# Two-part transformer block with attention, convolution, linear attention and expert layer

A Trainium2 kernel in Tile, and a series of changes to it. Each change is traced through the code, then its result is given.

The residual stream `xT` stays on chip, in one arena whose words `al` and `fr` hand out and take back, and semaphores are generated from the tracked reads and writes of those words. Weights are loaded by SP into staging buffers, and the scalar and vector engines split them into float16 high and low parts, from which `mm3` forms each product with three matmuls. The attention loop visits 32 pairs of token tile and head: `scores` fills a pair of PSUM banks, `expo` writes probabilities to one of four `b_p` buffers, and an iteration later `ptrans` and `pv` transpose them and multiply by the values into `banks[6]`. Between these steps the generator `gemms` advances the convolution branch, which inside the loop accumulates in `banks[7]` and ends by adding its output to `xT`. `attn_norm` normalises finished tiles, and `proj` adds their projection to `xT` and sums the squares into `rst` for the next norm.

## The inputs

The reference program's inputs, by name, type and shape:

~~~text
x: float32 [1, 512, 1024]
c: float32 [1, 1024]
ctx: float32 [1, 256, 1024]
c_ctx: float32 [1024]
w_ada: float32 [1, 1024, 9216]
b_ada: float32 [1, 9216]
norm_ffn1: float32 [1, 1024]
w_ffn1_in: float32 [1, 1024, 5632]
w_ffn1_out: float32 [1, 2816, 1024]
norm_mix: float32 [1, 1024]
w_mix_in: float32 [1, 1024, 2304]
q_norm: float32 [1, 64]
k_norm: float32 [1, 64]
conv_w: float32 [1, 3, 512]
attn_out_norm: float32 [1, 512]
conv_out_norm: float32 [1, 512]
w_mix_out: float32 [1, 1024, 1024]
norm_ffn2: float32 [1, 1024]
w_ffn2_in: float32 [1, 1024, 5632]
w_ffn2_out: float32 [1, 2816, 1024]
final_norm: float32 [1024]
c_2: float32 [1, 1024]
ctx_2: float32 [1, 256, 1024]
c_ctx_2: float32 [1024]
w_mod_2: float32 [1, 1024, 6144]
b_mod_2: float32 [1, 6144]
norm1_w_2: float32 [1, 1024]
norm2_w_2: float32 [1, 1024]
w_in_2: float32 [1, 1024, 3616]
ret_decay_f_2: float32 [1, 4]
ret_decay_b_2: float32 [1, 4]
gla_gk_up_f_2: float32 [1, 16, 256]
gla_gk_bias_f_2: float32 [1, 256]
gla_gk_up_b_2: float32 [1, 16, 256]
gla_gk_bias_b_2: float32 [1, 256]
w_out_2: float32 [1, 1024, 1024]
peer_w_q_2: float32 [1, 1024, 2048]
peer_k1_2: float32 [1, 8, 128, 128]
peer_k2_2: float32 [1, 8, 128, 128]
peer_down_2: float32 [1, 16384, 1024]
peer_up_2: float32 [1, 16384, 1024]
norm_f_w_2: float32 [1024]
~~~

## The kernel

This version passes the check below. Parts that the changes do not touch are left out, as marked.

~~~python
from contextlib import ExitStack
import numpy as np
import concourse.bass as bass
import concourse.tile as tile
from concourse import mybir
F32 = mybir.dt.float32
F16 = mybir.dt.float16
U32 = mybir.dt.uint32
I32 = mybir.dt.int32
AF = mybir.ActivationFunctionType
ALU = mybir.AluOpType
AX = mybir.AxisListType.X
MUL, ADD, SUB = ALU.mult, ALU.add, ALU.subtract
P = 128
D = 1024
KT = 8
T = 512
NT = 4
TC = 256
DFF = 2816
NJ = 22
EPS = 1e-6
NEG = -3.0e38
WS = 64.0
AS = 0.125
US = 4.0
GS = 16.0
GW = 32768.0
EX = 32
NPRE, NRES, LEAD = 48, 2, 14
TAIL = 8
NSPM = 4
NUP, NROW = 8, 6
NTR, GF = 12, 42
PRE = (4, 2, 2)
def constants():
# ... lines 37 to 55 left out
    def rope(nf):
        inv = (f(10000.0) ** (-np.arange(nf, dtype=f) / f(nf))).astype(f)
        ang = np.concatenate([row[:, None] * inv, col[:, None] * inv], 1).astype(f)
        return [a.reshape(NT, P, 2 * nf).transpose(1, 0, 2).reshape(P, -1).astype(f) for a in (np.cos(ang), np.sin(ang))]
# ... lines 60 to 62 left out
    for k, v in c.items():
        off[k] = (o, v.shape[1])
        o += v.shape[1]
        arrs.append(v)
    return np.ascontiguousarray(np.concatenate(arrs, 1)), off
class Stop(Exception):
    pass
class Rot:
    def __init__(self, items):
        self.items, self.i = items, 0
    def __call__(self):
        r = self.items[self.i % len(self.items)]
        self.i += 1
        return r
def shp(ap, shape):
    if len(shape) == 1:
        return ap
    names = "abcde"[:len(shape)]
    return ap.rearrange(f"p ({' '.join(names)}) -> p {' '.join(names)}", **dict(zip(names, shape)))
class Buf:
    def __init__(self, ap, off, n):
        self.ap, self.off, self.n = ap, off, n
    def f(self, *shape, at=0):
        n = int(np.prod(shape))
        assert at + n <= self.n
        return shp(self.ap[:, at:at + n], shape)
    def h(self, *shape, at=0):
        n = int(np.prod(shape))
        assert at % 2 == 0 and n % 2 == 0 and at + n <= 2 * self.n
        return shp(self.ap[:, at // 2:(at + n) // 2].bitcast(F16), shape)
    def u(self, *shape, at=0):
        n = int(np.prod(shape))
        return shp(self.ap[:, at:at + n].bitcast(U32), shape)
NARENA = 51900
def build(tc, A, cst, coff, out, stop=None, dbg=None):
# ... lines 98 to 100 left out
    sb = es.enter_context(tc.tile_pool(name="sb", bufs=1))
    psp = es.enter_context(tc.tile_pool(name="psp", bufs=1, space=bass.MemoryType.PSUM))
    drp = es.enter_context(tc.tile_pool(name="drp", bufs=1, space=bass.MemoryType.DRAM))
    es.enter_context(tc.manual_schedule())
    es.enter_context(nc.allow_non_contiguous_dma(reason="strided weight tiles"))
    V, S, G, PE, SP = nc.vector, nc.scalar, nc.gpsimd, nc.tensor, nc.sync
    arena = sb.tile([P, NARENA], F32, name="arena")
    holes = [(0, NARENA)]
    def al(n, top=False):
        n = -(-n // 8) * 8
        for i in (range(len(holes) - 1, -1, -1) if top else range(len(holes))):
            o, m = holes[i]
            if m >= n:
# ... lines 114 to 119 left out
                if holes[i][1] == 0:
                    holes.pop(i)
                return b
        raise MemoryError(f"arena: {n} wanted, {holes}")
    def fr(*bs):
        for b in bs:
            holes.append((b.off, b.n))
        holes.sort()
        i = 0
        while i + 1 < len(holes):
            if holes[i][0] + holes[i][1] == holes[i + 1][0]:
                holes[i] = (holes[i][0], holes[i][1] + holes[i + 1][1])
                holes.pop(i + 1)
            else:
                i += 1
    def room(n):
        return any(m >= n for _, m in holes)
    banks = [psp.tile([P, 512], F32, name=f"bank{i}") for i in range(8)]
    def checkpoint(name, ap):
        if dbg is not None and name in dbg:
            n = ap.shape[1:]
            o = dbg[name][:ap.shape[0], :int(np.prod(n))]
            if len(n) > 1:
                o = shp(o, tuple(n))
            G.dma_start(o, ap)
        if stop == name:
            raise Stop
    def mm(o, l, r, start=True, stop=True):
        PE.matmul(o, l, r, start=start, stop=stop)
    def tr(o, i):
        PE.transpose(o, i, (ident if i.dtype == F32 else ident16)[:i.shape[0], :i.shape[0]])
    def mm3(o, ws, xs, first=True, last=True):
        n = len(ws)
        for k in range(n):
            (wh, wl), (xh, xl) = ws[k], xs[k]
            mm(o, wh, xh, first and k == 0, False)
            mm(o, wh, xl, False, False)
            mm(o, wl, xh, False, last and k == n - 1)
    def act(o, i, f=AF.Copy, **kw):
        S.activation(o, i, f, **kw)
    flip = [0]
    def copy(o, i):
        flip[0] ^= 1
        if flip[0]:
            act(o, i)
        else:
            V.tensor_copy(o, i)
    def stt(o, a, s, b, op0, op1):
        V.scalar_tensor_tensor(o, a, s, b, op0=op0, op1=op1)
    def tt(o, a, b, op, e=None):
        (e or V).tensor_tensor(o, a, b, op=op)
    def tsc(o, a, s, op, s2=None, op2=None, e=None):
        if op2 is None:
            (e or V).tensor_scalar(o, a, s, None, op0=op)
        else:
            (e or V).tensor_scalar(o, a, s, s2, op0=op, op1=op2)
    W4 = {k: v[0] for k, v in A.items() if len(v.shape) == 4}
    W = {k: (v[0] if len(v.shape) == 3 and v.shape[0] == 1 else v) for k, v in A.items()}
    def cdma(o, key, eng=None):
        a, n = coff[key]
        (eng or S).dma_start(o, cst[:, a:a + n])
    NSTG, NSPL = 2, 5
    stg_free = [al(2048) for _ in range(NSTG)]
    raw_free = []
    spl_free = [al(2048) for _ in range(NSPL)]
    q_load, q_raw, q_split = [], [], []
    staged, ready = {}, {}
    def pump_load():
        while q_load and stg_free:
            key, fn = q_load.pop(0)
            staged[key] = stg_free.pop(0)
            fn(staged[key])
            q_split.append(key)
    def pump_raw():
        while q_raw and raw_free:
            key, fn = q_raw.pop(0)
            staged[key] = raw_free.pop(0)
            fn(staged[key])
    info = {}
    ops = []
    def pump_start():
        pump_load()
        if ops or not (q_split and spl_free):
            return
        key = q_split.pop(0)
        b, s = staged.pop(key), spl_free.pop(0)
        m, sc_ = info[key]
        raw, hi, lo = b.f(m), s.h(m), s.h(m, at=s.n)
        cs = [slice(c, min(c + 1024, m)) for c in range(0, m, 1024)]
        ops.extend((True, lambda c=c: act(hi[:, c], raw[:, c], scale=sc_)) for c in cs)
        ops.extend((False, lambda c=c: stt(lo[:, c], raw[:, c], sc_, hi[:, c], MUL, SUB)) for c in cs)
        def fin():
            ready[key] = s
            stg_free.append(b)
            pump_load()
        ops.append((False, fin))
    def pump_one():
        pump_start()
        if ops:
            ops.pop(0)[1]()
            if len(ops) == 1:
                ops.pop(0)[1]()
    def pump_hi():
        pump_start()
        while ops and ops[0][0]:
            ops.pop(0)[1]()
    def pump_lo():
        while ops:
            ops.pop(0)[1]()
    def pump_split(n=99):
        pump_start()
        while n > 0 and ops:
            pump_lo()
            n -= 1
            if n:
                pump_start()
    def need(key):
        while key not in ready:
            before = len(ready)
            pump_split(1)
            assert len(ready) > before, (key, q_split[:3], len(spl_free), len(stg_free), list(staged))
        return ready[key]
    def need_raw(key):
        pump_raw()
        return staged[key]
    def done_raw(key):
        raw_free.append(staged.pop(key))
        pump_raw()
    def done(key):
        spl_free.append(ready.pop(key))
    def ring(lst, n, size=2048):
        while len(lst) > n:
            fr(lst.pop())
        while len(lst) < n:
            lst.append(al(size))
    def wload(key, w, r0, nk, c0, ncol, scale=WS):
        src = w[r0:r0 + nk * P, c0:c0 + ncol].rearrange("(k p) c -> p k c", p=P)
        info[key] = (nk * ncol, scale)
        q_load.append((key, lambda b: SP.dma_start(b.f(nk, ncol), src)))
    def rload(key, eng):
        kind, c, h = key
        src = W["w_ada" if kind == "ada" else "w_mod_2"][512 * h:512 * h + 512, 512 * c:512 * c + 512]
        q_raw.append((key, lambda b: eng.dma_start(b.f(4, 512), src.rearrange("(k p) c -> p k c", p=P))))
    def wk(b, nk, ncol, c0, n=P):
        h, l = b.h(nk, ncol), b.h(nk, ncol, at=2048)
        return [(h[:, k, c0:c0 + n], l[:, k, c0:c0 + n]) for k in range(nk)]
    small = lambda n: al(n).f(n)
    ident, ones, iota = small(P), small(P), small(P)
    ident16 = al(64).h(P)
# ... lines 269 to 271 left out
    tmps = [b.f(512) for b in tmpb]
    tmp = Rot(tmps)
    m3 = mods.rearrange("p (n j) -> p n j", j=2)
    m23 = mods2.rearrange("p (n j) -> p n j", j=2)
# ... lines 276 to 280 left out
    def vrow(t, name, ap, n):
        S.dma_start(rows[t][r[t]:r[t] + n, :], ap)
        vi[name] = 128 * t + r[t]
        r[t] += n
    r8 = lambda ap: ap.rearrange("(r p) -> r p", p=P)
    r8b = lambda ap: ap.rearrange("o (r p) -> (o r) p", p=P)
    cdma(ident, "ident")
    vrow(0, "c", r8b(A["c"]), 8)
# ... lines 289 to 306 left out
    for c in (2, 0, 1, 3):
        if c == 3:
            pump_load()
            SP.dma_start(ctok, A["ctx"][0].rearrange("(a p) d -> p a d", p=P))
        for h in range(2):
# ... lines 312 to 325 left out
    for t in range(2):
        tr(banks[t][:, 0:P], rows[t])
        V.tensor_copy(vec[:, P * t:P * t + P], banks[t][:, 0:P])
    col = lambda name, n=0: vec[:, vi[name] + n:vi[name] + n + 1]
    cols = lambda name, n: vec[:, vi[name]:vi[name] + n]
    scv = sc.rearrange("p (k j) -> p k j", j=4)
    act(sc.rearrange("p (k j) -> p j k", j=4), vec[:, 0:32].rearrange("p (j k) -> p j k", j=4), AF.Silu)
    XA, XB, XC = slice(0, 256), slice(256, 512), slice(512, 768)
    def ssq(r_, src, first):
        if first:
            act(r_, src, AF.Square)
        else:
            t = tmp()[:, :src.shape[-1]]
            act(t, src, AF.Square)
            tt(r_, r_, t, ADD)
    def rstd(r_, n, bank):
        b = bank[:, :r_.shape[-1]]
        mm(b, ones, r_)
        act(r_, b, AF.Sqrt, bias=eps, scale=1.0 / n)
        V.reciprocal(r_, r_)
    def split(src, hi, lo, add=0.0):
        if isinstance(add, float):
            act(hi, src)
            tt(lo, src, hi, SUB)
        else:
            act(hi, src, AF.Identity, bias=add)
            stt(lo, src, add, hi, ADD, SUB)
    def coef(mc, g, m, i_sc, j):
        stt(mcv[:, mc, :], m[:, 8 * i_sc:8 * i_sc + 8, j], 1.0, cols(g, 8), ADD, MUL)
    def modnorm_g(src, r_, mc, m, i_sh, j, hi, lo):
        late = None
        for k in range(KT):
            t = tmp()[:, :src.shape[-1]]
            add = m[:, 8 * i_sh + k, j:j + 1]
            stt(t, src[:, k], mcv[:, mc, k:k + 1], r_, MUL, MUL)
            act(hi[:, k], t, AF.Identity, bias=add)
            if late:
                late()
            late = lambda k=k, t=t, add=add: stt(lo[:, k], t, add, hi[:, k], ADD, SUB)
            yield
        late()
    def modnorm(*args):
        for _ in modnorm_g(*args):
            pass
    def modnorm_x(cs, *args):
        return modnorm_g(xT[:, :, cs], rst[:, cs], *args, hx[0][:, :, cs], hx[1][:, :, cs])
    def step(g, n=1):
        for _ in range(n):
            if next(g, 1):
                return
    def drain(g):
        for _ in g:
            pass
    def norm_mod(src, N, bank, r_, g, m, i_sh, i_sc, j, dst, mc):
        for k in range(KT):
            ssq(r_, src[:, k, :], k == 0)
        rstd(r_, D, bank)
        coef(mc, g, m, i_sc, j)
        modnorm(src, r_, mc, m, i_sh, j, *dst)
    def hpair(b, n):
        return b.h(KT, n), b.h(KT, n, at=KT * n)
# ... lines 387 to 390 left out
    def to_features(tok, dst, bk=bk):
        for k in range(0, KT, 2):
            b = bk()
            for kk in range(2):
                for a in range(2):
                    tr(b[:, 256 * kk + P * a:256 * kk + P * a + P], tok[:, a, P * (k + kk):P * (k + kk) + P])
            copy(dst[:, k:k + 2], b.rearrange("p (a b) -> p a b", a=2))
# ... lines 398 to 407 left out
    def mods_of(kind):
        return (m3, vi["b_ada"]) if kind == "ada" else (m23, vi["b_mod"])
# ... lines 410 to 423 left out
    def mods_fin(kind, c, na):
        m, bias = mods_of(kind)
        d = m[:, 4 * c:4 * c + 4, 0:na]
        for j in range(na):
            bank = banks[6 + j]
            for q in range(4):
                tr(bank[:, P * q:P * q + P], macc[j][:, P * q:P * q + P])
            V.tensor_reduce(d[:, :, j], bank.rearrange("p (n c) -> p n c", n=4), axis=AX, op=ADD)
        tt(d, d, vec[:, bias + 4 * c:bias + 4 * c + 4].unsqueeze(2).to_broadcast([P, 4, na]), ADD)
    def mhook():
        if pend:
            mods_fin(*pend.pop())
        if items and items[0] in staged:
            mods_half(items.pop(0))
# ... lines 438 to 481 left out
    def kouter(jobs, mid=None):
        for k in range(KT):
            if k == 4 and mid:
                mid()
            for o, w, x in jobs:
                (wh, wl), (xh, xl) = w[k], x[k]
                mm(o, wh, xh, k == 0, False)
                mm(o, wh, xl, False, False)
                mm(o, wl, xh, False, k == KT - 1)
    def ffn(tag, ctx, hook, mid=None):
        N = 768 if ctx else 512
        acts = []
        sets = Rot([(banks[0], banks[1], banks[2]), (banks[3], banks[4], banks[5])])
        C = hk(hc) if ctx else None
        for ch in range(11):
# ... lines 497 to 502 left out
            for jj in range(2):
                b0, b1, b2 = bs[jj]
                for g in range(2):
# ... lines 506 to 509 left out
                    if jj == 1:
                        done((tag, ch, g))
                acts.append(al(N))
                a = acts[-1]
                ah, al_ = a.h(N), a.h(N, at=N)
                t1 = tmp()
                act(t1, b0, AF.Silu, scale=1.0 / WS)
                stt(t1, b1, AS / WS, t1, MUL, MUL)
                split(t1, ah[:, 0:512], al_[:, 0:512])
                if ctx:
                    t2 = tmp()[:, 0:256]
                    act(t2, b2[:, 0:256], AF.Silu, scale=1.0 / WS)
                    stt(t2, b2[:, 256:512], AS / WS, t2, MUL, MUL)
# ... lines 523 to 525 left out
                pump_split(1)
        return acts
    def ffn_out(tag, acts, ctx, gx, gc, hook, post, more=None, stat=None):
        stat = stat or (lambda cs: rstd(rst[:, cs], D, banks[7]))
        N = 768 if ctx else 512
        sets = Rot([(banks[0], banks[1]), (banks[2], banks[3])])
        A_ = [(a.h(N), a.h(N, at=N)) for a in acts]
        part = lambda hh, cs: [(h[:, cs], l[:, cs]) for h, l in A_[11 * hh:11 * hh + 11]]
        X_ = slice(0, 512)
        def evac(n, cs, b):
            x_, g = (cT[:, n], gc) if cs is XC else (xT[:, n, cs], gx)
            stt(x_, b, g[:, n:n + 1], x_, MUL, ADD)
            ssq(rst[:, cs], x_, n == 0)
            if more:
                more(n, cs)
# ... lines 541 to 556 left out
        prev = None
        for i, cs in enumerate(([XC] if ctx else []) + [XA, XB]):
            b = banks[4 + i][:, 0:256]
            for hh in range(2):
                mm3(b, ws[hh], part(hh, cs), hh == 0, hh == 1)
                if hh == 0 and prev is not None:
                    stat(prev)
            evac(n, cs, b)
            if prev is not None:
                post(prev)
            prev = cs
        for hh in range(2):
            done((tag, n, hh))
        fr(*acts)
    acts = ffn("f1", True, mhook)
    coef(0, "norm_mix", m3, 4, 0)
    coef(1, "norm_mix", m3, 4, 1)
# ... lines 574 to 591 left out
    def mix_norm(cs):
        if cs is XC:
            while pend:
                mods_fin(*pend.pop())
            modnorm(cT, rst[:, XC], 1, m3, 3, 1, *hc)
        else:
            drain(modnorm_x(cs, 0, m3, 3, 0))
    HG = 0.5 / (WS * AS)
    tsc(mcv[:, 2:4, :], m3[:, 16:24, :].rearrange("p k j -> p j k"), HG, MUL)
    if items[0][2]:
        mods_half(items.pop(0))
    while pend:
        mods_fin(*pend.pop())
    macc = [b_h.f(512), b_h.f(512, at=512)]
    ffn_out("f1o", acts, True, mcv[:, 2, :], mcv[:, 3, :], mhook, mix_norm)
    while len(items) > 16:
        mhook()
    ring(raw_free, 0)
    while pend:
        mods_fin(*pend.pop())
    fr(b_m1)
    checkpoint("modsx", m3[:, :, 0])
    checkpoint("mods2c", m23[:, 0:16, 1])
    checkpoint("x1", b_x.f(4096))
    checkpoint("c1", b_c.f(2048))
    IW = 1.0 / WS
    ring(spl_free, len(spl_free) + 2)
    fr(b_c)
    b_h2 = al(4096)
    h2 = hpair(b_h2, T)
    b_qT, b_kT, b_v = al(8 * 256), al(2 * 2 * 384), al(6 * 128)
    qT, kT, vv = b_qT.h(8, T), b_kT.h(2, 2, 768), b_v.h(6, 2, 2, 64)
    b_qk = [al(512) for _ in range(NT)]
    b_k, b_kc, b_ro, b_t1, b_t2 = al(512), al(256), al(512), al(512), al(512)
    b_q2, b_k2, b_sm = [al(512) for _ in range(2)], al(6 * 256), al(64)
    b_rp = al(256 + 128)
    cos1, sin1, g2 = b_rp.f(NT, 32), b_rp.f(NT, 32, at=128), b_rp.f(2, 64, at=256)
    cdma(b_rp.f(128), "cos1", SP)
    cdma(b_rp.f(128, at=128), "sin1", SP)
    SP.dma_start(g2[:, 0, :], A["q_norm"].to_broadcast([P, 64]))
    SP.dma_start(g2[:, 1, :], A["k_norm"].to_broadcast([P, 64]))
    tsc(g2[:, 0, :], g2[:, 0, :], 0.125, MUL)
    tbk, rbk, gbk = Rot(banks[0:4]), Rot(banks[4:6]), Rot([banks[2], banks[3], banks[0], banks[1]])
    tok = lambda h, a: [(x_[:, P * a:P * a + P], y_[:, P * a:P * a + P]) for x_, y_ in hk(h)]
    def put_v(st, src):
        vs = src.rearrange("p (g d) -> p g d", g=2)
        act(vv[:, st, :, 0, :], vs, scale=IW)
        stt(vv[:, st, :, 1, :], vs, IW, vv[:, st, :, 0, :], MUL, SUB)
    gq = lambda i, n: g2[:, i:i + 1, :].to_broadcast([P, n, 64])
    sq, sk, skc = b_sm.f(NT, 8), b_sm.f(8, at=32), b_sm.f(4, at=40)
    k2 = b_k2.h(6, 2, 2, 2, 64)
    def ssum(x, n, r_):
        t = b_t1.f(n, 64)
        act(t, x, AF.Square)
        V.tensor_reduce(r_, t, axis=AX, op=ADD)
    def hstat(r_):
        act(r_, r_, AF.Sqrt, bias=eps, scale=1.0 / 64)
        V.reciprocal(r_, r_)
    def hscale(x, n, r_, i):
        tt(x, x, r_.unsqueeze(2).to_broadcast([P, n, 64]), MUL)
        tt(x, x, gq(i, n), MUL)
    def rope1(x, tiles, g):
        sh = (len(tiles), g, 32)
        x01, ro = x.rearrange("p (a g) (f t) -> p a g f t", g=g, t=2), b_ro.f(*sh, 2)
        r1, r2 = b_t1.f(*sh), (b_t2.f(*sh), b_t2.f(*sh, at=256))
        cb, sb_ = (t_[:, tiles[0]:tiles[-1] + 1].unsqueeze(2).to_broadcast([P, *sh]) for t_ in (cos1, sin1))
        for i, cc in enumerate((sb_, cb)):
            tt(r2[i], x01[:, :, :, :, 1], cc, MUL, G)
        for i, (ca, op) in enumerate(((cb, SUB), (sb_, ADD))):
            tt(r1, x01[:, :, :, :, 0], ca, MUL)
            tt(ro[:, :, :, :, i], r1, r2[i], op)
        return b_ro.f(8, 64)
    def put_k(st, n, src):
        o = k2[:, st:st + n]
        act(o[:, :, :, 0, 0, :], src)
        tt(o[:, :, :, 1, 0, :], src, o[:, :, :, 0, 0, :], SUB)
        for g in range(2):
            V.tensor_copy(o[:, :, g, :, 1, :], o[:, :, g, :, 0, :])
    def tr_k(st):
        b = rbk().bitcast(F16)
        for g in range(2):
            for i in range(2):
                tr(b[:, P * (2 * g + i):P * (2 * g + i) + P], k2[:, st, g, i].rearrange("p a b -> p (a b)"))
        copy(kT[:, :, :, P * st:P * st + P], b[:, 0:512].rearrange("p (g i t) -> p g i t", g=2, i=2))
    def ctx_keys():
        ssum(b_kc.f(4, 64), 4, skc)
        hstat(skc)
        hscale(b_kc.f(4, 64), 4, skc, 1)
        put_k(0, 2, b_kc.f(2, 2, 64))
    def keys():
        x = b_k.f(8, 64)
        ssum(x, 8, sk)
        hstat(b_sm.f(40))
        hscale(x, 8, sk, 1)
        put_k(2, 4, rope1(x, range(NT), 2).rearrange("p (a g) d -> p a g d", g=2))
    def q_heads(a):
        x = b_qk[a].f(8, 64)
        hscale(x, 8, sq[:, a], 0)
        yield
        rf = rope1(x, [a], 8)
        yield
        q2 = b_q2[a % 2].h(8, 2, 64)
        act(q2[:, :, 0, :], rf)
        yield
        tt(q2[:, :, 1, :], rf, q2[:, :, 0, :], SUB)
        yield
        tr_q(a)
    def tr_q(a):
        q2, b = b_q2[a % 2].h(8, 2, 64), rbk().bitcast(F16)
        for h in range(8):
            tr(b[:, P * h:P * h + P], q2[:, h].rearrange("p a b -> p (a b)"))
        act(qT[:, :, P * a:P * a + P], b.rearrange("p (h t) -> p h t", h=8))
    mixw = {2: wk(need(("mix", 2)), KT, 256, 0, 256)}
    for a in range(2):
        b = tbk()
        mm3(b[:, 0:256], tok(hc, a), mixw[2])
        act(b_kc.f(2, 128)[:, a], b[:, 0:128], scale=IW)
        put_v(a, b[:, 128:256])
    rstd(rst[:, XB], D, banks[7])
    mix_norm(XB)
    for ch in range(2):
        mixw[ch] = wk(need(("mix", ch)), KT, 256, 0, 256)
    for a in range(NT):
        b, b2 = tbk(), tbk()
        mm3(b2[:, 0:256], tok(hx, a), mixw[2])
        mm3(b[:, 0:256], tok(hx, a), mixw[0])
        mm3(b[:, 256:512], tok(hx, a), mixw[1])
        act(b_k.f(NT, 128)[:, a], b2[:, 0:128], scale=IW)
# ... lines 720 to 723 left out
            ctx_keys()
        if a > 1:
            tr_k(a - 2)
        pump_split(1)
    for ch in range(3):
        done(("mix", ch))
    ring(spl_free, max(0, NSPM - len(ready)))
    fr(b_hc, b_kc)
    keys()
    b_gc, b_cu, b_sc = al(2 * 512), al(4 * 514), al(2048)
    cu, scn = b_cu.f(4, 514), b_sc.f(4, T)
    V.memset(cu[:, :, 0:1], 0.0)
    V.memset(cu[:, :, 513:514], 0.0)
    tsc(mcv[:, 2, :], m3[:, 40:48, 0], IW, MUL)
    def gemms():
        for kind, ch in (("c", 5), ("u", 7), ("c", 6), ("u", 8), ("b", 3), ("b", 4)):
            w = need(("mix", ch))
            for q in range(2):
                b, w_, x_ = gbk(), wk(w, KT, 256, P * q), hk(hx)
                mm3(b, w_[0:4], x_[0:4], True, False)
                yield
                yield
                mm3(b, w_[4:8], x_[4:8], False, True)
                yield
                n = 2 * ((ch - 3) % 2) + q
                if kind == "c":
                    act(b_gc.f(2, 512)[:, q], b, scale=IW)
                elif kind == "u":
                    stt(cu[:, n, 1:513], b, IW, b_gc.f(2, 512)[:, q], MUL, MUL)
                    act(scn[:, n], cu[:, n, 1:513], scale=col("conv_w", 4 + n))
                    stt(scn[:, n], cu[:, n, 0:512], col("conv_w", n), scn[:, n], MUL, ADD)
                    stt(scn[:, n], cu[:, n, 2:514], col("conv_w", 8 + n), scn[:, n], MUL, ADD)
                else:
                    stt(scn[:, n], b, IW, scn[:, n], MUL, MUL)
                    ssq(rst[:, 0:512], scn[:, n], n == 0)
                if q:
                    done(("mix", ch))
                yield
        rstd(rst[:, 0:512], 512, gbk())
        for k in range(4):
            t = tmp()
            stt(t, scn[:, k, :], col("conv_out", k), rst[:, 0:512], MUL, MUL)
            split(t, h2[0][:, 4 + k], h2[1][:, 4 + k])
            if k % 2:
                yield
        for n in range(KT):
            b, w = gbk(), wk(need(("mixo", 1, n // 4)), 4, 512, P * (n % 4))
            mm3(b, w, hk(h2)[4:8])
            yield
            stt(xT[:, n], b, mcv[:, 2, n:n + 1], xT[:, n], MUL, ADD)
            if n % 4 == 3:
                done(("mixo", 1, n // 4))
            yield
    b_su, b_gr = al(192), al(512)
    grow = b_gr.f(512)
    SP.dma_start(grow, A["attn_out_norm"].to_broadcast([P, 512]))
    sums, nm = b_su.f(NT, 8, 2), Rot([b_su.f(8, at=64 + 8 * i) for i in range(4)])
    ss4, rs = b_su.f(8, at=96), b_su.f(NT, 8, at=104)
    b_at = b_qk
    b_p = [al(768) for _ in range(4)]
    b_pt = [al(768) for _ in range(3)]
    pr, ptr_ = Rot(b_p), Rot(b_pt)
    spair, pbk = Rot([(banks[0], banks[1]), (banks[2], banks[3])]), rbk
    obk = banks[6]
    def scores(a, h):
        g = h // 4
        q = qT[:, h, P * a:P * a + P]
        n, s_ = nm(), spair()
        for j in range(2):
            for i in range(2):
                mm(s_[j][:, 0:384], q, kT[:, g, i, 384 * j:384 * j + 384], i == 0, i == 1)
            V.tensor_reduce(n[:, j:j + 1], s_[j][:, 0:384], axis=AX, op=ALU.max, negate=True)
        tt(n[:, 2:3], n[:, 0:1], n[:, 1:2], ALU.min)
        return a, h, n, s_
    def expo(a, h, n, s_):
        p = pr().f(2, 384)
        for j in range(2):
            act(p[:, j], s_[j][:, 0:384], AF.Exp, bias=n[:, 2:3], accum_out=sums[:, a, h, j:j + 1])
        return a, h, p
    def ptrans(a, h, p):
        pt = ptr_().h(6, 2, P)
        for j in range(2):
            b = pbk()
            for i in range(3):
                tr(b[:, P * i:P * i + P], p[:, j, P * i:P * i + P])
            src = b[:, 0:384].rearrange("p (s t) -> p s t", s=3)
            hi = pt[:, 3 * j:3 * j + 3, 0]
            act(hi, src)
            tt(pt[:, 3 * j:3 * j + 3, 1], src, hi, SUB)
        return a, h, pt
    def pv(a, h, pt):
        o = obk[:, 64 * h:64 * h + 64]
        g = h // 4
        for st in range(6):
            mm(o, pt[:, st, 0], vv[:, st, g, 0], st == 0, False)
            mm(o, pt[:, st, 0], vv[:, st, g, 1], False, False)
            mm(o, pt[:, st, 1], vv[:, st, g, 0], False, st == 5)
        if h == 7:
            tt(rs[:, a], sums[:, a, :, 0], sums[:, a, :, 1], ADD)
            V.reciprocal(rs[:, a], rs[:, a])
            tt(b_at[a].f(8, 64), obk.rearrange("p (h d) -> p h d", h=8), rs[:, a].unsqueeze(2).to_broadcast([P, 8, 64]), MUL)
    def attn_norm(tiles):
        for a in tiles:
            act(tmp(), b_at[a].f(512), AF.Square, accum_out=ss4[:, a:a + 1])
        st = ss4[:, tiles[0]:tiles[-1] + 1]
        act(st, st, AF.Sqrt, bias=eps, scale=1.0 / 512)
        V.reciprocal(st, st)
        for a in tiles:
            at = b_at[a].f(512)
            stt(at, at, ss4[:, a:a + 1], grow, MUL, MUL)
            b = pbk()
            for k in range(4):
                tr(b[:, P * k:P * k + P], at[:, P * k:P * k + P])
            split(b.rearrange("p (k t) -> p k t", k=4), h2[0][:, 0:4, P * a:P * a + P], h2[1][:, 0:4, P * a:P * a + P])
    def proj(n, cs, b):
        w = wk(need(("mixo", 0, n // 4)), 4, 512, P * (n % 4))
        o = b[:, 0:256]
        mm3(o, w, hk(h2, cs)[0:4])
        stt(xT[:, n, cs], o, mcv[:, 2, n:n + 1], xT[:, n, cs], MUL, ADD)
        ssq(rst[:, cs], xT[:, n, cs], n == 0)
    gm, qh = gemms(), q_heads(0)
    step(gm, 8)
    step(qh, 4)
    pump_split(1)
    step(gm, 8)
    for st in range(2, 6):
        tr_k(st)
    drain(qh)
    gbk.items[:] = [banks[7]]
    last, pa_ = None, 0
    for i in range(8 * NT + 1):
        if i < 8 * NT:
            sc_ = scores(i // 8, i % 8)
        if last:
            pt_ = ptrans(*last)
        step(gm)
        if i >= NT * 8 - 6:
            proj(pa_, XA, pbk())
            pa_ += 1
        if i < 24 and i % 8 == 0:
            qh = q_heads(1 + i // 8)
        if i < 8 * NT:
            new = expo(*sc_)
        step(gm)
        if last:
            pv(*pt_)
        last = new if i < 8 * NT else None
        step(qh)
        pump_one()
        if i == 24:
            attn_norm([0, 1])
    drain(gm)
    attn_norm([2, 3])
    checkpoint("sc", b_sc.f(2048))
    checkpoint("mx", h2[0])
    fr(b_ro, b_t1, b_t2, *b_q2, b_k2, b_k, b_sm, b_rp, b_gc, b_cu)
    ring(spl_free, 6 - len(ready))
    mbk = Rot([banks[7], banks[0], banks[1]])
    for n in range(pa_, 8):
        proj(n, XA, mbk())
    coef(0, "norm_ffn2", m3, 7, 0)
    na = None
    for n in range(8):
        proj(n, XB, mbk())
        if n == 0:
            rstd(rst[:, XA], D, banks[4])
            na = modnorm_x(XA, 0, m3, 6, 0)
        step(na, 2)
        if n % 4 == 3:
            done(("mixo", 0, n // 4))
        if n > 4:
            pump_split(1)
    drain(na)
    checkpoint("x2", b_x.f(4096))
    fr(b_h2, b_sc, b_su, b_gr, *b_at, *b_p, *b_pt, b_qT, b_kT, b_v)
    ring(spl_free, 7 - len(ready))
    hxk = hk(hx)
    b_m1 = al(512)
    macc = [b_m1.f(512)]
    ring(raw_free, 2)
    for key in items:
        rload(key, G)
    pump_raw()
# ... lines 907 to 909 left out
    def mid():
        rstd(rst[:, XB], D, banks[7])
        drain(modnorm_x(XB, 0, m3, 6, 0))
    def ctx_stat():
        for k in range(KT):
            ssq(rst[:, XC], cT[:, k], k == 0)
        rstd(rst[:, XC], D, banks[2])
        fr(b_ct)
    def ctx_norm():
        coef(1, "norm1", m23, 1, 1)
        modnorm(cT, rst[:, XC], 1, m23, 0, 1, *hc)
        fr(b_c)
    jobs = {3: lambda: to_features(ctok, cT, Rot([banks[2], banks[5]])), 5: ctx_stat, 7: ctx_norm}
    cnt = [0]
    def f2_hook():
        mhook()
        jobs.get(cnt[0], lambda: None)()
        cnt[0] += 1
    acts = ffn("f2", False, f2_hook, mid)
    while pend:
        mods_fin(*pend.pop())
    ring(raw_free, 0)
# ... lines 932 to 934 left out
    DK = b_lg.f(8, 8, at=32)
    b_kc, b_cn, b_T, b_gu, b_r2, b_M, b_Q = al(8), al(512), al(768), al(512), al(512), al(512), al(1024)
    cn, TM, GU = b_cn.f(4, P), b_T.f(6 * P), b_gu.f(512)
    M, Q = b_M.f(4, P), b_Q.f(2, 4, P)
# ... lines 939 to 955 left out
    def decays():
# ... lines 957 to 967 left out
        tt(lt[2], lt[2], lt[0], MUL)
        tsc(LG, LG, 0.0, ALU.min)
        tt(LG, LG, lt[2], SUB)
        for i in range(8):
            act(DK[:, i, :], b_kc.f(8), AF.Exp, scale=LG[:, i:i + 1])
    def decay_masks():
        for h in range(4):
            act(M[:, h], cn[:, 0], AF.Exp, scale=LG[:, h:h + 1])
            t = tmp()[:, 0:P]
            act(t, cn[:, 1], AF.Exp, scale=LG[:, 4 + h:5 + h])
            tt(M[:, h], M[:, h], T_le, MUL)
# ... lines 979 to 989 left out
    def more(n, cs):
        t = tmp()[:, :cs.stop - cs.start] if n else r12[:, cs]
        act(t, xT[:, n, cs], AF.Square, scale=col("final_norm", n))
        if n:
            tt(r12[:, cs], r12[:, cs], t, ADD)
    def stat2(cs):
        r_ = r12[:, cs]
        stt(r_, rst[:, cs], EPS, r_, MUL, ADD)
        mm(banks[7][:, 0:256], ones, r_)
        act(r_, banks[7][:, 0:256], AF.Sqrt, bias=eps2, scale=1.0 / D)
        V.reciprocal(r_, r_)
    def norm2x(cs):
        drain(modnorm_g(xT[:, :, cs], r12[:, cs], 0, m23, 0, 0, hx[0][:, :, cs], hx[1][:, :, cs]))
    jobs = [decays, decay_masks]
    ffn_out("f2o", acts, False, mcv[:, 2, :], None, lambda: jobs and jobs.pop(0)(), norm2x, more, stat2)
    fr(b_kc, b_cn)
    checkpoint("x3", b_x.f(4096))
    checkpoint("mods2", m23[:, :, 0])
    def final_x(cs, bank):
        rstd(rst[:, cs], D, bank)
        for k in range(KT):
            stt(xT[:, k, cs], xT[:, k, cs], col("final_norm", k), rst[:, cs], MUL, MUL)
            yield
    RKS = 128.0 ** -0.5
    IN2 = {"rq": (0, 2), "rk": (2, 2), "rv": (4, 2), "rg": (6, 2), "gq": (8, 1), "gk": (9, 1), "gv": (10, 2), "gg": (12, 2)}
    pb, tb, sb_ = Rot(banks[0:3]), Rot(banks[3:5]), Rot(banks[5:7])
    def units_of(name):
        c, n = IN2[name]
        return [wk(need(("in", c + i)), KT, 256, 0, 256) for i in range(n)]
    def units_done(name, drop=0):
        c, n = IN2[name]
        for i in range(n):
            done(("in", c + i))
        ring(spl_free, len(spl_free) - drop)
        pump_split(n)
    def tokproj(name, h, tiles, evac):
        ws = units_of(name)
        for a in tiles:
            b = pb()
            for i, w in enumerate(ws):
                mm3(b[:, 256 * i:256 * i + 256], tok(h, a), w)
            evac(a, b[:, 0:256 * len(ws)])
            yield
    def to_act(dst, scale=IW, f=AF.Copy):
        return lambda a, b: act(dst[:, a], b, f, scale=scale)
    def rope2(x_, a):
        x1, x2 = (x_[:, a].rearrange("p (h t f) -> p h t f", h=4, t=2)[:, :, i] for i in range(2))
        fa, fb, fo = (t_.f(4, 64) for t_ in b_ro)
# ... lines 1038 to 1043 left out
        tt(x2, fa, fo, ADD)
    def to_heads_T(x_, dst, a):
        b = tb()
        for h in range(4):
            tr(b[:, P * h:P * h + P], x_[:, a, P * h:P * h + P])
        copy(dst[:, :, P * a:P * a + P], b.rearrange("p (h t) -> p h t", h=4))
# ... lines 1050 to 1069 left out
    SR = lambda d, c: bSR[d, c].f(4, P)
# ... lines 1071 to 1148 left out
    LT = [tmp(), tmp()]
# ... lines 1150 to 1179 left out
    def head_T(c, e, y):
        b = tb()
        for h in range(4):
            tr(b[:, P * h:P * h + P], e.f(4, P)[:, h])
        split(b.rearrange("p (h t) -> p h t", h=4), y[0][:, :, P * c:P * c + P], y[1][:, :, P * c:P * c + P])
# ... lines 1185 to 1188 left out
    def ret_scores(c):
        b = sb_()
        for h in range(4):
            mm(b[:, P * h:P * h + P], kT[:, h, P * c:P * c + P], qT[:, h, P * c:P * c + P])
        tt(b_A[c % 2].f(4, P), hv(b), M, MUL)
# ... lines 1194 to 1237 left out
    SG = lambda d, c: bSG[d, c].f(2, 256)
# ... lines 1239 to 1253 left out
    def gla_ctx_s():
        for d in range(2):
            kd, b = b_kd[d].f(2, 256), sb_()
            for p in range(2):
                for a in range(2):
                    mm(b[:, 256 * p:256 * p + 256], kd[:, a, P * p:P * p + P], gvc[:, a, 256 * p:256 * p + 256], a == 0, a == 1)
            bv = b.rearrange("p (a v) -> p a v", a=2)
            for a in range(2):
                copy(SG(d, 0 if d == 0 else 3)[64 * a:64 * a + 64, :, P * a:P * a + P], bv[64 * a:64 * a + 64, :, P * a:P * a + P])
    def gk_T(p):
        b = tb()
        for a in range(NT):
            tr(b[:, P * a:P * a + P], gk[:, a, P * p:P * p + P])
        copy(gkT[:, p], b)
    def gla_sums():
        b = tb()
        for c in range(NT):
            for d in range(2):
                for p in range(2):
                    q = 8 * d + 2 * c + p
                    mm(b[:, q:q + 1], la[:, c, 256 * d + P * p:256 * d + P * p + P], ones[:, 0:1])
        act(b_ds.f(16), b[:, 0:16], AF.Exp, scale=1.0 / 16)
# ... lines 1276 to 1323 left out
    X = [b.f(2, 2, P) for b in b_X[:2]]
# ... lines 1325 to 1341 left out
    def gla_scores(c):
        Am, km, qm = b_A[c % 2].f(2, 4, P), b_km[c % 2].f(2, 2, 2, P), b_qm[c % 2].f(2, 2, 2, P)
        for d in range(2):
            b = sb_()
            for p in range(2):
                for a in range(2):
                    mm(b[:, 256 * p + P * a:256 * p + P * a + P], km[:, d, p, a], qm[:, d, p, 0])
            mask = (T_le if d == 0 else T_ge).bitcast(U32).unsqueeze(1).to_broadcast([P, 4, P])
            V.copy_predicated(Am[:, d], mask, hv(b))
# ... lines 1351 to 1395 left out
    def wout(n, cs):
        w = wk(need(("wout", n // 2)), KT, 256, P * (n % 2))
        b = pb()[:, 0:256]
        mm3(b, w[4:8], hk(yg, cs))
        stt(xT[:, n, cs], b, mcv[:, 2, n:n + 1], xT[:, n, cs], MUL, ADD)
        ssq(rst[:, cs], xT[:, n, cs], n == 0)
# ... lines 1402 to 1427 left out
    NE, GE = P, 8
    NGR = NE // GE
# ... lines 1430 to 1432 left out
    sscr = drp.tile([NPRE - NRES, P, ND], F32, name="sscr")
# ... lines 1434 to 1439 left out
    def dn_load():
        e = se[0]
        if e < NE:
            SP.dma_start(b_dn[e % 2].f(D), W["peer_down_2"][P * e:P * e + P, :])
            se[0] += 1
# ... lines 1445 to 1463 left out
    def s_lo():
        while trb:
            pe, dl, b, bv, dh = trb.pop(0)
            if pe:
                PE.matmul(b, negi, dh.rearrange("p k e -> p (k e)"), start=False, stop=True, skip_group_check=True)
                act(dl, bv, scale=WS)
            else:
                stt(dl, bv, WS, dh, MUL, SUB)
    def s_mm(half):
        e = se[2]
        dt_ = b_DT[e % 2]
# ... lines 1475 to 1498 left out
    def sp(n=1):
        for _ in range(n):
            if se[2] < NPRE:
                pieces[se[3] % 4]()
                se[3] += 1
    for _ in range(2):
        dn_load()
    NV = NT * 8 * 2 * 16
    b_V, b_I, b_TS, b_PO = al(NV), al(NV), al(NV // 2), al(NV // 2)
    Vt, It = b_V.f(NT, 8, 32), b_I.u(NT, 8, 32)
    TS, PO = b_TS.f(NT, 8, 16), b_PO.u(NT, 8, 16)
# ... lines 1510 to 1526 left out
    ROWS = ((0, 1, 16, 0), (1, 1, 8, 16), (2, 2, 5, 24), (4, 4, 3, 34), (8, 8, 1, 46))
# ... lines 1528 to 1539 left out
    def bg(n):
        while n and bgq:
            g_ = bgq[0]
            if next(g_, 1):
                bgq.remove(g_)
            else:
                n -= 1
    gbk = Rot(banks[4:8])
    def finish_h():
        rstd(rst[:, XB], D, banks[7])
        drain(modnorm_x(XB, 0, m23, 3, 0))
# ... lines 1551 to 1664 left out
    gscr = drp.tile([NB, P, P, 32], F32, name="gscr")
# ... lines 1666 to 1669 left out
    def gates_out(b, nb, q):
        Gs = b_Gs[nb % 2].f(P, 32)
        act(Gs[:, :, 4 * q:4 * q + 4], b.rearrange("p (t i) -> p i t", t=4), scale=1.0 / GW)
        if q == 7:
            SP.dma_start(gscr[nb], Gs)
    def gates_flush():
        while gpend:
            gates_out(*gpend.pop(0))
# ... lines 1678 to 1698 left out
    NS = P // EX
# ... lines 1700 to 1702 left out
    def spread():
        for s_ in range(NS):
            o = slice(EX * s_, EX * s_ + EX)
            S.dma_start(ix[1][o], ix1[0:EX, o])
            S.dma_start(b_gx.f(EX)[o], gw[0:EX, 1].rearrange("p k h -> p (k h)")[:, o])
    def acc_init(g_):
        for q in range(2):
            b = gbk()
            for k in range(4):
                for i in range(2):
                    x_ = hx[i][:, 4 * q + k, 0:P] if g_ == 0 else hx1.h(2, KT, P)[:, i, 4 * q + k]
                    mm(b[:, P * k:P * k + P], x_, ident16, i == 0, i == 1)
            copy(b_acc[g_].f(D)[:, 512 * q:512 * q + 512], b)
# ... lines 1716 to 1742 left out
    def fetch_to(n):
        while nf[0] < n:
            step(fetch)
            nf[0] += 1
    gcnt = [0]
    def ghook():
        gcnt[0] += 1
        sp(2 if gcnt[0] % 8 else 3)
        pump_lo()
        if 4 < gcnt[0] < GF:
            fetch_to(nf[0] + 1)
        if gcnt[0] % 3 == 0:
            pump_hi()
# ... lines 1756 to 1778 left out
    def load_gates(gr, hf):
        if gr < NGR:
            SP.dma_start(b_Gt[hf].f(NB, 4, 32),
                         gscr[:, :, GE * gr + 4 * hf:GE * gr + 4 * hf + 4, :].rearrange("b p i t -> p b i t"))
    def s_back(e):
        if NRES <= e < NPRE and e not in sg:
            sg[e] = al(ND, top=True)
            SP.dma_start(sg[e].f(ND), sscr[e - NRES])
# ... lines 1787 to 1802 left out
    def w_lo():
        if wlo:
            tt(*wlo.pop(0), SUB)
# ... lines 1806 to 1829 left out
    def tail_k(k, cs):
        x_ = xT[:, k, cs]
        ssq(rst[:, cs], x_, k == 0)
        act(x_, x_, scale=col("norm_f", k))
    def tail_T(k, a):
        tr(tbanks[a][k // 4][:, P * (k % 4):P * (k % 4) + P], xT[:, k, P * a:P * a + P])
# ... lines 1836 to 1924 left out
_INS = ["x", "c", "ctx", "c_ctx", "w_ada", "b_ada", "norm_ffn1", "w_ffn1_in", "w_ffn1_out", "norm_mix", "w_mix_in",
# ... lines 1926 to 1929 left out
def kernel(**inputs):
# ... lines 1931 to 1934 left out
    for name in _INS:
        a = np.ascontiguousarray(inputs[name])
        arrays[f"in_{name}_dram"] = a
        args[name] = nc.dram_tensor(f"in_{name}_dram", a.shape, mybir.dt.from_np(a.dtype), kind="ExternalInput").ap()
    cst, coff = constants()
    arrays["const_dram"] = cst
    cst_ap = nc.dram_tensor("const_dram", cst.shape, F32, kind="ExternalInput").ap()
    out = nc.dram_tensor("out_0_dram", (1, T, D), F32, kind="ExternalOutput").ap()
# ... lines 1943 to 1947 left out
~~~

## The check

Each version is built for the chip and then run in the instruction-level simulator with its race detector on. The run must end, and the outputs must be finite and agree with the reference within bounds. A version can fail by a data race (a PSUM bank conflict among them), a semaphore race, a deadlock, NaN or inf, wrong values, a read of memory that it has not written, or a refusal by the build. The simulator fills memory that was never written with NaN and refuses most reads of bytes that still belong to an earlier tile. Tile gives a tile its slot at its first write; tiles of one tag take their slots in the order in which the code first writes them, while other ready work may be reordered; a deadlock over slots is found when the kernel is built.

## Change 1, to the kernel above

~~~diff
--- before.py
+++ after.py
@@ -742,9 +742,7 @@
                 b, w_, x_ = gbk(), wk(w, KT, 256, P * q), hk(hx)
                 mm3(b, w_[0:4], x_[0:4], True, False)
                 yield
-                yield
                 mm3(b, w_[4:8], x_[4:8], False, True)
-                yield
                 n = 2 * ((ch - 3) % 2) + q
                 if kind == "c":
                     act(b_gc.f(2, 512)[:, q], b, scale=IW)
@@ -764,12 +762,12 @@
             t = tmp()
             stt(t, scn[:, k, :], col("conv_out", k), rst[:, 0:512], MUL, MUL)
             split(t, h2[0][:, 4 + k], h2[1][:, 4 + k])
-            if k % 2:
+            if k == 1:
                 yield
+        yield
         for n in range(KT):
             b, w = gbk(), wk(need(("mixo", 1, n // 4)), 4, 512, P * (n % 4))
             mm3(b, w, hk(h2)[4:8])
-            yield
             stt(xT[:, n], b, mcv[:, 2, n:n + 1], xT[:, n], MUL, ADD)
             if n % 4 == 3:
                 done(("mixo", 1, n // 4))
@@ -824,7 +822,7 @@
             tt(b_at[a].f(8, 64), obk.rearrange("p (h d) -> p h d", h=8), rs[:, a].unsqueeze(2).to_broadcast([P, 8, 64]), MUL)
     def attn_norm(tiles):
         for a in tiles:
-            act(tmp(), b_at[a].f(512), AF.Square, accum_out=ss4[:, a:a + 1])
+            act(b_p[a % 4].f(512), b_at[a].f(512), AF.Square, accum_out=ss4[:, a:a + 1])
         st = ss4[:, tiles[0]:tiles[-1] + 1]
         act(st, st, AF.Sqrt, bias=eps, scale=1.0 / 512)
         V.reciprocal(st, st)
@@ -841,11 +839,12 @@
         mm3(o, w, hk(h2, cs)[0:4])
         stt(xT[:, n, cs], o, mcv[:, 2, n:n + 1], xT[:, n, cs], MUL, ADD)
         ssq(rst[:, cs], xT[:, n, cs], n == 0)
-    gm, qh = gemms(), q_heads(0)
-    step(gm, 8)
+    gm = gemms()
+    step(gm, 2)
+    qh = q_heads(0)
     step(qh, 4)
+    step(gm, 2)
     pump_split(1)
-    step(gm, 8)
     for st in range(2, 6):
         tr_k(st)
     drain(qh)
@@ -857,14 +856,13 @@
         if last:
             pt_ = ptrans(*last)
         step(gm)
-        if i >= NT * 8 - 6:
+        if i >= 26:
             proj(pa_, XA, pbk())
             pa_ += 1
         if i < 24 and i % 8 == 0:
             qh = q_heads(1 + i // 8)
         if i < 8 * NT:
             new = expo(*sc_)
-        step(gm)
         if last:
             pv(*pt_)
         last = new if i < 8 * NT else None
~~~

The change has `gemms` yield less often, steps it once per iteration after a shorter prelude, writes `proj`'s unchanged start as `i >= 26`, and sends `attn_norm`'s squares to `b_p[a % 4]` instead of `tmp()`. Two things are to be checked: whether each `xT[:, n]` has its `gemms` addition before `proj` squares it into `rst`, and whether `attn_norm` at `i == 24` writes only `b_p` buffers that `ptrans` has finished reading.

The prelude steps `gemms` four times, and iteration `i` gives it step `5 + i`. Twelve projections take two steps each, steps 25 and 26 normalise, and step `27 + n` runs `stt(xT[:, n], b, mcv[:, 2, n:n + 1], xT[:, n], MUL, ADD)`, which is iteration `22 + n`. `proj(pa_, XA, pbk())` reaches block `n` at iteration `26 + n`, and block 7 after `drain(gm)`. Every addition comes before its square.

`expo` calls `pr()` once per iteration, so iteration `i` writes `b_p[i % 4]`, and `last` passes that buffer to `ptrans` in iteration `i + 1`. At `i == 24` `expo` fills `b_p[0]` with 768 probabilities per row for tile 3, head 0. `attn_norm([0, 1])` follows in the same iteration, and for `a = 0` its Square writes 512 words of `b_p[0]`.

The Square is the later write, so the transposes of iteration 25 read it. For 512 of 768 keys, head 0 of tokens 384 to 511 is weighted by squares of tile 0's attention output, while `sums` keeps the exponentials' total. Those tokens come out wrong.

Verdict: it gives wrong values.

Result: the version gave wrong values.

~~~text
output 0 (1, 512, 1024): relative error 4.311e-01 (under 2e-2 is asked for); farthest at (0, 461, 86): 3.702254295349121 for -17.847766876220703
~~~

## Change 2, to the kernel above

~~~diff
--- before.py
+++ after.py
@@ -196,43 +196,36 @@
             staged[key] = raw_free.pop(0)
             fn(staged[key])
     info = {}
-    ops = []
-    def pump_start():
+    half = []
+    def pump_hi():
         pump_load()
-        if ops or not (q_split and spl_free):
-            return
+        if not (q_split and spl_free):
+            return False
         key = q_split.pop(0)
         b, s = staged.pop(key), spl_free.pop(0)
         m, sc_ = info[key]
-        raw, hi, lo = b.f(m), s.h(m), s.h(m, at=s.n)
-        cs = [slice(c, min(c + 1024, m)) for c in range(0, m, 1024)]
-        ops.extend((True, lambda c=c: act(hi[:, c], raw[:, c], scale=sc_)) for c in cs)
-        ops.extend((False, lambda c=c: stt(lo[:, c], raw[:, c], sc_, hi[:, c], MUL, SUB)) for c in cs)
-        def fin():
-            ready[key] = s
-            stg_free.append(b)
-            pump_load()
-        ops.append((False, fin))
-    def pump_one():
-        pump_start()
-        if ops:
-            ops.pop(0)[1]()
-            if len(ops) == 1:
-                ops.pop(0)[1]()
-    def pump_hi():
-        pump_start()
-        while ops and ops[0][0]:
-            ops.pop(0)[1]()
+        hi, lo = s.h(m), s.h(m, at=s.n)
+        for c in range(0, m, 1024):
+            c = slice(c, min(c + 1024, m))
+            act(hi[:, c], b.f(m)[:, c], scale=sc_)
+            half.append((lo[:, c], b.f(m)[:, c], sc_, hi[:, c], MUL, SUB))
+        half.append((key, b, s))
+        return True
     def pump_lo():
-        while ops:
-            ops.pop(0)[1]()
+        while half:
+            x_ = half.pop(0)
+            if len(x_) > 3:
+                stt(*x_)
+            else:
+                key, b, ready[key] = x_
+                stg_free.append(b)
+                pump_load()
     def pump_split(n=99):
-        pump_start()
-        while n > 0 and ops:
+        pump_load()
+        while n > 0 and (half or (q_split and spl_free)):
+            half or pump_hi()
             pump_lo()
             n -= 1
-            if n:
-                pump_start()
     def need(key):
         while key not in ready:
             before = len(ready)
@@ -631,7 +624,7 @@
     SP.dma_start(g2[:, 0, :], A["q_norm"].to_broadcast([P, 64]))
     SP.dma_start(g2[:, 1, :], A["k_norm"].to_broadcast([P, 64]))
     tsc(g2[:, 0, :], g2[:, 0, :], 0.125, MUL)
-    tbk, rbk, gbk = Rot(banks[0:4]), Rot(banks[4:6]), Rot([banks[2], banks[3], banks[0], banks[1]])
+    tbk, rbk, gbk = Rot(banks[0:4]), Rot(banks[4:6]), Rot(banks[7:8])
     tok = lambda h, a: [(x_[:, P * a:P * a + P], y_[:, P * a:P * a + P]) for x_, y_ in hk(h)]
     def put_v(st, src):
         vs = src.rearrange("p (g d) -> p g d", g=2)
@@ -687,15 +680,10 @@
     def q_heads(a):
         x = b_qk[a].f(8, 64)
         hscale(x, 8, sq[:, a], 0)
-        yield
         rf = rope1(x, [a], 8)
-        yield
         q2 = b_q2[a % 2].h(8, 2, 64)
         act(q2[:, :, 0, :], rf)
-        yield
         tt(q2[:, :, 1, :], rf, q2[:, :, 0, :], SUB)
-        yield
-        tr_q(a)
     def tr_q(a):
         q2, b = b_q2[a % 2].h(8, 2, 64), rbk().bitcast(F16)
         for h in range(8):
@@ -742,9 +730,7 @@
                 b, w_, x_ = gbk(), wk(w, KT, 256, P * q), hk(hx)
                 mm3(b, w_[0:4], x_[0:4], True, False)
                 yield
-                yield
                 mm3(b, w_[4:8], x_[4:8], False, True)
-                yield
                 n = 2 * ((ch - 3) % 2) + q
                 if kind == "c":
                     act(b_gc.f(2, 512)[:, q], b, scale=IW)
@@ -764,12 +750,12 @@
             t = tmp()
             stt(t, scn[:, k, :], col("conv_out", k), rst[:, 0:512], MUL, MUL)
             split(t, h2[0][:, 4 + k], h2[1][:, 4 + k])
-            if k % 2:
+            if k == 1:
                 yield
+        yield
         for n in range(KT):
             b, w = gbk(), wk(need(("mixo", 1, n // 4)), 4, 512, P * (n % 4))
             mm3(b, w, hk(h2)[4:8])
-            yield
             stt(xT[:, n], b, mcv[:, 2, n:n + 1], xT[:, n], MUL, ADD)
             if n % 4 == 3:
                 done(("mixo", 1, n // 4))
@@ -824,7 +810,7 @@
             tt(b_at[a].f(8, 64), obk.rearrange("p (h d) -> p h d", h=8), rs[:, a].unsqueeze(2).to_broadcast([P, 8, 64]), MUL)
     def attn_norm(tiles):
         for a in tiles:
-            act(tmp(), b_at[a].f(512), AF.Square, accum_out=ss4[:, a:a + 1])
+            act(b_p[a % 4].f(512), b_at[a].f(512), AF.Square, accum_out=ss4[:, a:a + 1])
         st = ss4[:, tiles[0]:tiles[-1] + 1]
         act(st, st, AF.Sqrt, bias=eps, scale=1.0 / 512)
         V.reciprocal(st, st)
@@ -841,38 +827,40 @@
         mm3(o, w, hk(h2, cs)[0:4])
         stt(xT[:, n, cs], o, mcv[:, 2, n:n + 1], xT[:, n, cs], MUL, ADD)
         ssq(rst[:, cs], xT[:, n, cs], n == 0)
-    gm, qh = gemms(), q_heads(0)
-    step(gm, 8)
-    step(qh, 4)
+    gm = gemms()
+    q_heads(0)
+    step(gm, 2)
     pump_split(1)
-    step(gm, 8)
+    step(gm, 2)
     for st in range(2, 6):
         tr_k(st)
-    drain(qh)
-    gbk.items[:] = [banks[7]]
-    last, pa_ = None, 0
-    for i in range(8 * NT + 1):
+    tr_q(0)
+    q0, q1, q2_ = [], [], []
+    for i in range(8 * NT + 3):
         if i < 8 * NT:
-            sc_ = scores(i // 8, i % 8)
-        if last:
-            pt_ = ptrans(*last)
+            q0.append(scores(i // 8, i % 8))
         step(gm)
-        if i >= NT * 8 - 6:
-            proj(pa_, XA, pbk())
-            pa_ += 1
-        if i < 24 and i % 8 == 0:
-            qh = q_heads(1 + i // 8)
-        if i < 8 * NT:
-            new = expo(*sc_)
-        step(gm)
-        if last:
-            pv(*pt_)
-        last = new if i < 8 * NT else None
-        step(qh)
-        pump_one()
+        if q0 and (len(q0) > 1 or i >= 8 * NT):
+            q1.append(expo(*q0.pop(0)))
+        if i < 24 and i % 8 == 1:
+            q_heads(1 + i // 8)
+        if i < 24 and i % 8 == 6:
+            tr_q(1 + i // 8)
+        if q1 and (len(q1) > 2 or i >= 8 * NT):
+            q2_.append(ptrans(*q1.pop(0)))
+        if q2_ and (len(q2_) > 1 or i >= 8 * NT):
+            pv(*q2_.pop(0))
         if i == 24:
             attn_norm([0, 1])
+        (pump_lo if i % 3 else pump_hi)()
     drain(gm)
+    pa_ = 0
+    while q1 or q2_:
+        if q1:
+            q2_.append(ptrans(*q1.pop(0)))
+        pv(*q2_.pop(0))
+        proj(pa_, XA, banks[7])
+        pa_ += 1
     attn_norm([2, 3])
     checkpoint("sc", b_sc.f(2048))
     checkpoint("mx", h2[0])
~~~

The change deepens the attention loop with queues `q0`, `q1` and `q2_`, makes `q_heads` a plain function, keeps `gbk` on `banks[7]`, squares into `b_p`, and rewrites weight splitting around `half`. Two things are to be checked: whether the `b_p` buffers that `attn_norm` writes hold no probabilities still queued in `q1`, and whether `half` completes every split before `need` returns its key or `ring` counts slots.

`scores` puts pair `i` into `q0` at iteration `i`, `expo` takes it one iteration later, and `ptrans` waits for `len(q1) > 2`. Iteration `i` thus exponentiates pair `i - 1` and transposes pair `i - 3`, leaving pairs `i - 2` and `i - 1` in `q1`. At `i == 24` those are 22 and 23, held in `b_p[2]` and `b_p[3]`. `attn_norm([0, 1])` writes `b_p[0]` and `b_p[1]`, whose pairs 20 and 21 were transposed at iterations 23 and 24, the second by an earlier line of iteration 24. `q1` is empty before `attn_norm([2, 3])`.

`pump_hi` appends the `stt` tuples and then `(key, b, s)`. `pump_lo` pops until `half` is empty and sets `ready[key]` at that last tuple. `need` goes through `pump_split(1)`, which runs `pump_lo` whether or not `half` already held a split, so a ready key has both parts issued. The loop's last line calls `pump_hi` at multiples of three and `pump_lo` at the other iterations, so iteration 34, the last, calls `pump_lo`. `ring(spl_free, 6 - len(ready))` therefore finds every slot in `spl_free` or `ready`.

Verdict: it passes the check.

Result: the version passed the check.

## Change 3, on top of change 2

~~~diff
--- before.py
+++ after.py
@@ -624,7 +624,7 @@
     SP.dma_start(g2[:, 0, :], A["q_norm"].to_broadcast([P, 64]))
     SP.dma_start(g2[:, 1, :], A["k_norm"].to_broadcast([P, 64]))
     tsc(g2[:, 0, :], g2[:, 0, :], 0.125, MUL)
-    tbk, rbk, gbk = Rot(banks[0:4]), Rot(banks[4:6]), Rot(banks[7:8])
+    tbk, rbk, gbk = Rot(banks[0:4]), Rot(banks[4:6]), Rot([banks[2], banks[3], banks[0], banks[1]])
     tok = lambda h, a: [(x_[:, P * a:P * a + P], y_[:, P * a:P * a + P]) for x_, y_ in hk(h)]
     def put_v(st, src):
         vs = src.rearrange("p (g d) -> p g d", g=2)
~~~

The change makes `gbk` rotate over `banks[2]`, `banks[3]`, `banks[0]` and `banks[1]` instead of staying on `banks[7]`. Two things are to be checked: whether scores waiting in `q0` keep their `spair` banks intact until `expo` reads them, and whether a `gemms` accumulation left half done at a `yield` keeps its bank to itself until its second `mm3` and evacuation.

`spair` gives even iterations banks 0 and 1, odd ones banks 2 and 3, and `expo` reads a pair one iteration after its `scores`. The prelude's four steps finish two projections, in `banks[2]` and `banks[3]`, so the third `gbk()` returns `banks[0]`. That call falls at `i == 0`, just after the first `scores`. `mm3(b, w_[0:4], x_[0:4], True, False)` overwrites all 512 columns, and the scores in columns 0:384 are gone.

At `i == 1` the second `mm3` completes in `banks[0]`, and then `expo` exponentiates columns 0:384 with `bias=n[:, 2:3]`, the negated maximum of the lost scores. The bank holds a projection scaled by `WS = 64.0`, which that maximum does not bound. An entry more than about 88 above it exceeds fp32 and becomes inf.

The second place breaks later. The fifth `gbk()`, at `i == 4`, opens `banks[2]`, and `scores` restarts that bank at `i == 5`. By the Trainium skill's page "PSUM — Partial Sum Buffer", this clears the whole bank's bits, so the projection's first half is lost.

Verdict: it produces NaN or inf.

Result: the version produced NaN or inf.

~~~text
NonfiniteError: dt.float32@bank0_66_set:[[512, 128], [1, 384]]_acted has 4 nonfinite elements, 0.008138020833333332%
~~~

## Change 4, on top of change 2

~~~diff
--- before.py
+++ after.py
@@ -680,10 +680,15 @@
     def q_heads(a):
         x = b_qk[a].f(8, 64)
         hscale(x, 8, sq[:, a], 0)
+        yield
         rf = rope1(x, [a], 8)
+        yield
         q2 = b_q2[a % 2].h(8, 2, 64)
         act(q2[:, :, 0, :], rf)
+        yield
         tt(q2[:, :, 1, :], rf, q2[:, :, 0, :], SUB)
+        yield
+        tr_q(a)
     def tr_q(a):
         q2, b = b_q2[a % 2].h(8, 2, 64), rbk().bitcast(F16)
         for h in range(8):
~~~

The change puts four `yield` statements into `q_heads` and ends it with a call of `tr_q(a)`, leaving its callers as they are. Two things are to be checked: whether the calls `q_heads(0)` and `q_heads(1 + i // 8)` execute the body of `q_heads`, and whether `b_q2[a % 2]` holds the split queries of tile `a` whenever `tr_q(a)` transposes it into `qT`.

A Python function with `yield` in its body is a generator function: calling it builds an object, and its statements run only when something advances that object. `q_heads(0)` in the prelude and `q_heads(1 + i // 8)` in the loop are bare statements, whose object goes to no variable, `step` or `drain`. So `hscale`, `rope1`, the `act` into `q2` and the low-half `tt` are issued for none of the four tiles, and the added `tr_q(a)` is not reached.

`b_q2` is two `al(512)` buffers that get their values in those skipped statements, and `al` hands out arena words as they are. The separate `tr_q(0)` after the `tr_k` loop still runs. The calls `tr_k(0)` to `tr_k(5)` have taken `rbk` six times, so `tr_q(0)` gets `banks[4]` and transposes 1,024 float16 values per partition that are not queries.

Words never written are NaN. In a leftover fp32 word the low half is mantissa bits, and about one pattern in 32 has float16's exponent field all ones. NaN therefore enters `banks[4]`, before the first `scores`.

Verdict: it produces NaN or inf.

Result: the version produced NaN or inf.

~~~text
NonfiniteError: bank4_70 has 2111 nan elements, 1.610565185546875%
~~~

## Change 5, to the kernel above

~~~diff
--- before.py
+++ after.py
@@ -631,7 +631,7 @@
     SP.dma_start(g2[:, 0, :], A["q_norm"].to_broadcast([P, 64]))
     SP.dma_start(g2[:, 1, :], A["k_norm"].to_broadcast([P, 64]))
     tsc(g2[:, 0, :], g2[:, 0, :], 0.125, MUL)
-    tbk, rbk, gbk = Rot(banks[0:4]), Rot(banks[4:6]), Rot([banks[2], banks[3], banks[0], banks[1]])
+    tbk, rbk, gbk = Rot(banks[0:4]), Rot(banks[4:6]), Rot([banks[2], banks[3]])
     tok = lambda h, a: [(x_[:, P * a:P * a + P], y_[:, P * a:P * a + P]) for x_, y_ in hk(h)]
     def put_v(st, src):
         vs = src.rearrange("p (g d) -> p g d", g=2)
@@ -742,9 +742,7 @@
                 b, w_, x_ = gbk(), wk(w, KT, 256, P * q), hk(hx)
                 mm3(b, w_[0:4], x_[0:4], True, False)
                 yield
-                yield
                 mm3(b, w_[4:8], x_[4:8], False, True)
-                yield
                 n = 2 * ((ch - 3) % 2) + q
                 if kind == "c":
                     act(b_gc.f(2, 512)[:, q], b, scale=IW)
@@ -824,7 +822,7 @@
             tt(b_at[a].f(8, 64), obk.rearrange("p (h d) -> p h d", h=8), rs[:, a].unsqueeze(2).to_broadcast([P, 8, 64]), MUL)
     def attn_norm(tiles):
         for a in tiles:
-            act(tmp(), b_at[a].f(512), AF.Square, accum_out=ss4[:, a:a + 1])
+            act(b_p[a % 4].f(512), b_at[a].f(512), AF.Square, accum_out=ss4[:, a:a + 1])
         st = ss4[:, tiles[0]:tiles[-1] + 1]
         act(st, st, AF.Sqrt, bias=eps, scale=1.0 / 512)
         V.reciprocal(st, st)
@@ -841,11 +839,12 @@
         mm3(o, w, hk(h2, cs)[0:4])
         stt(xT[:, n, cs], o, mcv[:, 2, n:n + 1], xT[:, n, cs], MUL, ADD)
         ssq(rst[:, cs], xT[:, n, cs], n == 0)
-    gm, qh = gemms(), q_heads(0)
-    step(gm, 8)
+    gm = gemms()
+    step(gm, 2)
+    qh = q_heads(0)
     step(qh, 4)
+    step(gm, 2)
     pump_split(1)
-    step(gm, 8)
     for st in range(2, 6):
         tr_k(st)
     drain(qh)
@@ -857,14 +856,13 @@
         if last:
             pt_ = ptrans(*last)
         step(gm)
-        if i >= NT * 8 - 6:
+        if i >= 26:
             proj(pa_, XA, pbk())
             pa_ += 1
         if i < 24 and i % 8 == 0:
             qh = q_heads(1 + i // 8)
         if i < 8 * NT:
             new = expo(*sc_)
-        step(gm)
         if last:
             pv(*pt_)
         last = new if i < 8 * NT else None
~~~

The change shortens the `gemms` prelude, starts `gbk` on two banks, drops two yields per projection, steps `gemms` once per iteration, and has `attn_norm` square into `b_p[a % 4]`. Two things are to be checked: whether probabilities awaiting `ptrans` lie outside the `b_p` buffers that `attn_norm` writes at `i == 24`, and whether `gemms` has added to `xT[:, n]` before `proj` squares it into `rst`.

`pr` goes round four buffers, one `expo` per iteration, so iteration `i` fills `b_p[i % 4]` and `ptrans(*last)` reads it in iteration `i + 1`. At `i == 24` the new probabilities, tile 3 and head 0, are in `b_p[0]` when `attn_norm([0, 1])` runs at the end of that iteration. Its Square for `a = 0` overwrites the first 512 of 768 words. Iteration 25 transposes those squares as probabilities, so head 0 of tokens 384 to 511 is wrong.

After four prelude steps, iteration `i` runs step `5 + i` of `gemms`. The projections use 24 steps and the normalisation two. Each output block then has two yields, so the `stt` into `xT[:, n]` is step `28 + 2n`, iteration `23 + 2n`. `proj` takes block `n` at iteration `26 + n`. Block 3 meets both at 29, with `step(gm)` first. Block 4 is squared at 30 and added to at 31; blocks 5 and 6 are squared at 31 and 32, before `drain(gm)` adds to them.

This second fault leaves `rst[:, XA]` wrong for tokens 0 to 255. The overwritten probabilities come first, at iteration 24.

Verdict: it gives wrong values.

Result: the version gave wrong values.

~~~text
output 0 (1, 512, 1024): relative error 4.322e-01 (under 2e-2 is asked for); farthest at (0, 461, 86): 3.7028870582580566 for -17.847766876220703
~~~
